# A change to a kernel

A Trainium2 kernel in raw Bass. Each change is traced through the code before it is run; then its result is given, and at the end why.

## The inputs

From the reference program:

~~~python
D_MODEL = 1024
BATCH = 1
SEQ = 256
DEPTH = 2
N_MEM = 256
EPS = 1e-6
MOBA_HEADS = 8
MOBA_HEAD_DIM = 64
MOBA_BLOCK = 256
MOBA_TOPK = 3
MOBA_Q_CHUNK = 64
A_WIDTH = MOBA_HEADS * MOBA_HEAD_DIM
POOL_WINDOWS = (2, 4, 8, 16)
POOL_GROUP = 128
POOL_WIDTH = POOL_GROUP * len(POOL_WINDOWS)
EV_IN = 3 * A_WIDTH + POOL_WIDTH
EV_MIX = A_WIDTH + POOL_WIDTH
SGU_GROUPS = 4
SGU_GROUP = 128
SGU_CHUNK = 128
SGU_WIDTH = SGU_GROUPS * SGU_GROUP
DN_HEADS = 4
DN_HEAD_DIM = 128
DN_WIDTH = DN_HEADS * DN_HEAD_DIM
DN_CONV = 4
DN_CHUNK = 64
OD_SPLITS = [2 * SGU_WIDTH, 2 * SGU_WIDTH + 3 * DN_WIDTH,
             2 * SGU_WIDTH + 4 * DN_WIDTH, 2 * SGU_WIDTH + 4 * DN_WIDTH + DN_HEADS]
OD_IN = 2 * SGU_WIDTH + 4 * DN_WIDTH + 2 * DN_HEADS
OD_MIX = SGU_WIDTH + DN_WIDTH
XATTN_HEADS = 4
XATTN_HEAD_DIM = D_MODEL // XATTN_HEADS
D_FF = 256 * ((8 * D_MODEL // 3 + 255) // 256)
FFN_CONV = 3
N_EVEN = (DEPTH + 1) // 2
N_ODD = DEPTH // 2
RET_HEADS = 4
RET_DK = 256
NSA_HD = 64
def setup_inputs(seed=0):
    out = dict(first_inputs(seed))
    for name, value in second_inputs(seed + 1).items():
        if name != "x":
            out[name + "_2"] = value
    return out
def setup_inputs(seed=0):
    import zlib
    import numpy as np
    out = dict(_drawn_inputs(seed))
    spreads = {}
    factors = {'mem_norm': 8.0,
     'norm_xattn': 8.0,
     'sgu_ln_g': 8.0,
     'sgu_ln_b': 8.0,
     'sgu_b': 6.03,
     'dn_norm_g': 6.533,
     'norm_mix_g_2': 5.153,
     'cmp_pos_k_2': 8.0,
     'cmp_pos_v_2': 8.0,
     'norm_ffn_g_2': 5.214,
     'norm_final_g_2': 5.466}
    for name, (base, spread) in spreads.items():
        noise = np.random.default_rng([zlib.crc32(name.encode()), seed]).standard_normal(out[name].shape)
        drawn = base * np.exp(spread * noise) if base else spread * noise
        out[name] = __import__('jax').numpy.asarray(drawn.astype(out[name].dtype))
    for name, factor in factors.items():
        out[name] = (out[name] * factor).astype(out[name].dtype)
    return out
~~~

## The kernel

This version passes the check below. Parts that the changes do not touch are left out, as marked.

~~~python
from contextlib import ExitStack
import math
import numpy as np
import concourse.bass as bass
from concourse import mybir
F32 = mybir.dt.float32
F32R = mybir.dt.float32r
ALU = mybir.AluOpType
ACT = mybir.ActivationFunctionType
AX = mybir.AxisListType
P = 128
SEQ = 256
TT = SEQ // P
D = 1024
KT = D // P
EPS = 1e-6
# ... lines 17 to 29 left out
CMP_LEN, CMP_STRIDE = 32, 16
N_CMP = (SEQ - CMP_LEN) // CMP_STRIDE + 1
# ... lines 32 to 38 left out
HELD = 4
# ... lines 40 to 49 left out
def constants():
# ... lines 51 to 61 left out
        for lo, hi, k0, q0 in ((0, 256, 0, 0), (256, 384, 128, 128)):
# ... lines 63 to 74 left out
    end = np.arange(N_CMP) * CMP_STRIDE + CMP_LEN - 1
# ... lines 76 to 110 left out
        self.full, self.empty = full, empty
        self.used = [0] * len(full)
        self.uses = {}
    def take(self, pe, key, b):
        n = self.used[b]
        assert key not in self.uses, key
        self.uses[key] = (b, n)
        self.used[b] += 1
        if n:
            pe.wait_ge(self.empty[b], n)
    def wait_full(self, eng, key):
        b, n = self.uses[key]
        eng.wait_ge(self.full[b], n + 1)
    def wait_emptied(self, eng, key):
        b, n = self.uses[key]
        eng.wait_ge(self.empty[b], n + 1)
class Steps:
    def __init__(self, sem, names):
        self.sem, self.names, self.marked = sem, names, 0
    def mark(self, name):
        assert self.names[self.marked % len(self.names)] == name, (name, self.names[self.marked % len(self.names)])
        self.marked += 1
        return self.sem, 1
    def after(self, name, i=0):
        return self.sem, i * len(self.names) + self.names.index(name) + 1
def build(nc, I, consts, out):
    ctx = ExitStack()
    with ctx:
# ... lines 139 to 145 left out
        x_hi = sb("x_hi", [P, KT, SEQ], F32R)
        x_lo = sb("x_lo", [P, KT, SEQ], F32R)
        w_hi = sb("w_hi", [P, HELD, PIECE], F32R)
        w_lo = sb("w_lo", [P, HELD, PIECE], F32R)
        xs = sb("xs", [P, TT, D])
        E = sb("E", [P, 4, 512])
        PT = sb("PT", [P, 2, 512])
        ident = sb("ident", [P, P])
# ... lines 154 to 169 left out
        nothing = sb("nothing", [P, P + PIECE], F32R)
        half = sb("half", [P, 8])
        stats = sb("stats", [P, 8, 6])
        mv = sb("mv", [P, 8, 2])
        small = sb("small", [P, 24, 8])
        wba = sb("wba", [P, KT, 8])
        dn_row = sb("dn_row", [P, 2, 4])
        dn_g = sb("dn_g", [P, P])
# ... lines 178 to 199 left out
        c_level, o = at(o, 6, P)
# ... lines 201 to 223 left out
        d_gate, o = at(o, TT, 512)
        d_cv, o = at(o, 12, SEQ)
# ... lines 226 to 228 left out
        d_kd, o = at(o, 8, P)
        d_A, o = at(o, 8, P)
        d_QK, o = at(o, 8, P)
        o_inv = o
        d_B, o = at(o, 8, P)
        d_U, o = at(o, 8, P)
        d_T, o = at(o, 8, P)
        d_X, o = at(o, 8, P)
        d_state, o = at(o, 4, P)
        assert o <= REGION, o
        d_zu, o2 = at(o_inv, TT, 512)
        d_zv, o2 = at(o2, TT, 512)
        d_lng, o2 = at(o2, 512)
        d_lnb, o2 = at(o2, 512)
        d_ws, o2 = at(o2, 4, P)
        d_wsT, o2 = at(o2, 4, P)
# ... lines 245 to 284 left out
        d_vn = d_cv[:, 8:12, :].rearrange("p a b -> p (a b)").rearrange("p (e n) -> p e n", e=2)
        d_wT, d_u = d_B, d_T
        onehot = [E[:, 0, :], E[:, 1, :]]
        gain_row = xnT[:, 0:4, :].rearrange("p a b -> p (a b)")
        bank = [ctx.enter_context(nc.psum_tensor(f"bank{b}", [P, 512], F32)) for b in range(8)]
        full = [sem(f"bank_full{b}") for b in range(8)]
        empty = [sem(f"bank_empty{b}") for b in range(8)]
# ... lines 292 to 297 left out
        mixed_hi_ready = sem("mixed_hi_ready")
# ... lines 299 to 325 left out
        sgu = sem("sgu_rstd")
        sgu_stats = sem("sgu_stats")
        dn_act = sem("dn_act_steps")
        dn_dve = sem("dn_dve_steps")
        dn_pool = sem("dn_pool_steps")
# ... lines 331 to 457 left out
        def before_norm(key):
# ... lines 459 to 461 left out
            last = {"x": "mix", "f": "xo" if L < 2 else "out"}[key[1]]
# ... lines 463 to 466 left out
                return lambda k: g_both[:, k:k + 1]
            name = {"m": "norm_mix", "x": "norm_xattn", "f": "norm_ffn"}[key[1]] + ("_g_2" if L >= 2 else "")
            r0 = ROWS[name][0] + 8 * (L % 2)
            return lambda k: vecs[:, r0 + k:r0 + k + 1]
        def turned_bank(key, k):
# ... lines 472 to 482 stand in the diff
        xs_table = PT[0:NSA_HEADS, 0, 0:3 * P]
        scratch = nc.dram_tensor("distance_table", (P, NSA_HEADS, 3 * P), F32, kind="Internal").ap()
        class Head:
            def __init__(self, key, seq, ring_at, **kw):
                self.key, self.seq, self.at, self.kw = key, seq, ring_at, kw
        def causal_block1():
            out = []
            for a in range(A_HEADS):
                out.append(Head(("A", a), a, a, cross=False, n_exp=a,
                                q=lambda t, a=a: e_qT[:, a // 2, t * P:(t + 1) * P],
                                k=lambda n, a=a: e_kz[:, a, 0:n], bias=c_causal, gate=None,
                                v=lambda j, a=a: e_vz[:, j, a // 2, (a % 2) * P:(a % 2 + 1) * P],
                                half=(a // 2) % 2, first=a % 2 == 0, last=a % 2 == 1,
# ... lines 496 to 503 left out
        def nsa_heads(i):
            out = []
            for a in range(NSA_HEADS):
                for b, (kk, vv) in enumerate(((n_ks, n_vs), (n_kw, n_vw))):
                    g, par, n = a // 8, a % 2, 2 * a + b
                    out.append(Head(("N", i, n), 16 + i * 32 + n, n, cross=False, n_exp=8 + i * 32 + n,
# ... lines 510 to 514 left out
                                    half=(a // 2) % 2, first=(a % 2 == 0 and b == 0), last=(a % 2 == 1 and b == 1),
# ... lines 516 to 520 left out
        def _(pe):
            mm, tr = nc.tensor.matmul, nc.tensor.transpose
            def unit_at(name):
                return wait_landed(pe, name), 2 * (index[name] % 2)
            x_parts = (x_hi, x_lo)
# ... lines 526 to 544 left out
            def split_channel_major(name, x_hi, x_lo, key=None, second_half=None):
                b0 = 2 * (index[name] % 2)
                for p in range(PIECES):
# ... lines 548 to 554 left out
                    if p == 2 and second_half:
                        second_half()
# ... lines 557 to 559 left out
                    for k in range(4):
# ... lines 561 to 563 left out
                        stop = kh == 1 and k == 3 and (c % 2 == 1 or name not in AFTER_NORM)
                        m = mm(out_, view(w_hi)[:, k, :], x_hi[:, 4 * kh + k, :], start=start, stop=False)
                        if k == 0:
                            m.then_inc(piece_started, 1)
                        mm(out_, view(w_hi)[:, k, :], x_lo[:, 4 * kh + k, :], start=False, stop=False)
# ... lines 569 to 575 stand in the diff
                for k in range(KT):
                    if k == 2 and second_half:
                        second_half()
                    if k == 4 and after:
                        after()
# ... lines 581 to 586 stand in the diff
                        m = mm(bank[b0 + t][:, :], hi, view(w_hi), start=k == 0, stop=False)
                        if t == 0:
                            m.then_inc(piece_started, 1)
                        mm(bank[b0 + t][:, :], hi, view(w_lo), start=False, stop=False)
                        m = mm(bank[b0 + t][:, :], lo, view(w_hi), start=False, stop=k == KT - 1)
                        if k == KT - 1:
                            m.then_inc(full[b0 + t], 1)
            def rows_projection(tag, n_units, x_hi, x_lo, tiles, ready, before_last=None):
# ... lines 595 to 597 left out
                for u in range(n_units):
                    name = f"{tag}{u}"
                    ready(u)
                    for p in range(pieces(name)):
# ... lines 602 to 607 left out
                        for t in range(TT):
                            b = 2 * t + n
                            hi, lo = x_hi[:, kt, t * P:(t + 1) * P], x_lo[:, kt, t * P:(t + 1) * P]
# ... lines 611 to 633 left out
            def token_major(name, xT, c0=0, n=512, width=512, finish=True, banks=None, **kw):
                if name in SPLIT:
                    return split_token_major(name, *xT, **kw)
                s, b0 = unit_at(name)
                w = ring[:, s, 0:KT * width].rearrange("p (k n) -> p k n", k=KT)
                for t in range(TT):
                    b = banks[t] if banks else b0 + t
                    B.take(pe, (name, "t", t), b)
                    for k in range(KT):
                        m = mm(bank[b][:, 0:n], xT[:, k, t * P:(t + 1) * P], w[:, k, c0:c0 + n],
                               start=k == 0, stop=k == KT - 1)
                    m.then_inc(full[b], 1)
                if finish:
                    unit_done()
# ... lines 648 to 691 left out
            def values(hd):
# ... lines 693 to 706 left out
                first = kw["first"]
                if kw["extra"] is not None:
# ... lines 709 to 712 left out
                    first = False
# ... lines 714 to 813 left out
            for g in range(SGU_G):
                m = tr(bank[5][:, g * P:(g + 1) * P], d_ws[:, g, :], ident[:, :])
# ... lines 816 to 821 left out
            m.then_inc(full[4], 1)
            token_major("odg", x_parts)
            def token_major_heads(n, c0, b0):
                for t in range(TT):
                    B.take(pe, (n, t), b0 + t)
# ... lines 827 to 832 stand in the diff
            B.wait_emptied(pe, "wsT")
            for t in range(TT):
                B.take(pe, ("sgu", t), 6 + t)
                for g in range(SGU_G):
                    m = mm(bank[6 + t][:, g * P:(g + 1) * P], d_wsT[:, g, :], d_zv[:, t, g * P:(g + 1) * P], start=True, stop=True)
                m.then_inc(full[6 + t], 1)
            pe.wait_ge(*DA.after("silu2"))
            token_major_heads("vN", 8, 2)
            pe.wait_ge(*DV.after("squares"))
# ... lines 842 to 847 left out
            pe.wait_ge(*DV.after("g"))
# ... lines 849 to 852 left out
            for n, src, step in (("rowa", d_U, "diag_a"), ("rowb", d_T, "diag_b")):
                pe.wait_ge(*DV.after(step))
# ... lines 855 to 858 left out
            for n, c0, b0 in (("kk", 4, 0), ("kq", 0, 2)):
                for t in range(TT):
                    B.take(pe, (n, t), b0 + t)
                    for a in range(4):
                        m = mm(bank[b0 + t][:, a * P:(a + 1) * P], d_cv[:, 4 + a, t * P:(t + 1) * P],
# ... lines 864 to 875 stand in the diff
                        m = mm(bank[4 + t][:, a * P:(a + 1) * P], d_B[:, c, :], d_U[:, c, :], start=True, stop=True)
# ... lines 877 to 894 stand in the diff
                    m = mm(bank[4 + t][:, a * P:(a + 1) * P], d_kb[:, c, :], d_U[:, c, :], start=True, stop=True)
                m.then_inc(full[4 + t], 1)
                B.take(pe, ("u", t), 6 + t)
                for a in range(4):
# ... lines 899 to 941 stand in the diff
                L = 2 + i
                key, ffn_key = f"{L}m", f"{L}f"
                channel_major(f"{L}qr0", x_parts, key=key, second_half=lambda: turn_h(key, 1))
                channel_major(f"{L}qr1", x_parts)
                spread_rstd(key)
                for j in range(2):
                    channel_major(f"{L}kr{j}", x_parts)
                for j in range(4):
                    token_major(f"{L}vr{j}", x_parts)
                pe.wait_ge(rotated, i * 8 + 8)
                for a in range(RET_HEADS):
                    b = 4 + a % 2
                    B.take(pe, ("rs", L, a), b)
                    for lo, hi, k0, q0 in ((0, 256, 0, 0), (256, 384, P, P)):
# ... lines 956 to 1069 left out
        def _(sp):
# ... lines 1071 to 1093 left out
            def load_constants():
                for dst, name in ((c_pool.rearrange("p a b c -> p (a b c)"), "pool"), (c_causal, "causal"), (c_cum, "cum"),
# ... lines 1096 to 1098 left out
                    sp.dma_start(dst, consts[:, c:c + w]).then_inc(const_loads, 16)
                c = CONST["level0"][0]
                sp.dma_start(c_level.rearrange("p a b -> p (a b)"), consts[:, c:c + 6 * P]).then_inc(const_loads, 16)
                sp.dma_start(e_poolw, I["pool_w"][0].rearrange("g c d -> c g d")).then_inc(const_loads, 16)
                sp.dma_start(wba[:, :, :], I["od_w_in"][0][:, 3072:3080].rearrange("(k p) n -> p k n", p=P)).then_inc(const_loads, 16)
                sp.dma_start(dn_row[:, 0, :], I["dn_dt_bias"].broadcast_to([P, 4])).then_inc(const_loads, 16)
                sp.dma_start(dn_row[:, 1, :], I["dn_a_log"].broadcast_to([P, 4])).then_inc(const_loads, 16)
                sp.dma_start(dn_g[:, :], I["dn_norm_g"].broadcast_to([P, P])).then_inc(const_loads, 16)
                assert CONST_LOADS == 16
            for n, (name, halves) in enumerate(units):
# ... lines 1109 to 1112 left out
                for dst, src in halves:
                    sp.dma_start(dst(n % RING), src).then_inc(landed[n % RING], 16)
# ... lines 1115 to 1120 left out
        def _(pool):
            tt, ts = nc.gpsimd.tensor_tensor, nc.gpsimd.tensor_scalar
# ... lines 1123 to 1126 left out
            def reciprocal_rms(key):
                pool.wait_ge(ms_ready, RMS.index(key) + 1)
                if key == "mem":
                    tt(rstd2[:, :], ms2[:, :], half[:, 0:2], ALU.pow).then_inc(rstd_ready, 1)
# ... lines 1131 to 1134 left out
                else:
                    tt(rstd[:, :], ms[:, :], half[:, 0:2], ALU.pow).then_inc(rstd_ready, 1)
            def remainders(*names, first=0, end=None):
                for name in names:
                    for p in range(first, end or pieces(name)):
                        pool.wait_ge(w_hi_ready, first_piece[name] + (p + 1))
                        src, view = piece_of(name, index[name] % RING, p)
                        tt(view(w_lo), src, view(w_hi), ALU.subtract).then_inc(w_lo_ready, 1)
# ... lines 1143 to 1154 left out
            def ffn(L):
                remainders(f"{L}up0")
                reciprocal_rms(f"{L}f")
                remainders(*[f"{L}up{j}" for j in range(1, FF_UNITS)], *[f"{L}down{j}" for j in range(DOWN_UNITS)])
            ffn(0)
            remainders("ozu")
            reciprocal_rms("1m")
            nc.gpsimd.memset(d_xp[:, :, 0:DN_CONV - 1], 0.0)
            nc.gpsimd.memset(d_state, 0.0).then_inc(*DP.mark("zero_xp"))
            remainders("ozv", "odq", "odk")
            pool.wait_ge(*SG.after("stats"))
            ts(mv[:, 0:2, 1], mv[:, 0:2, 1], EPS, None, ALU.add)
            pool.drain()
            tt(mv[:, 0:2, 1], mv[:, 0:2, 1], half[:, 0:2], ALU.pow).then_inc(*sgu_pool.mark("rstd"))
# ... lines 1169 to 1186 stand in the diff
            for i in range(2):
                L = 2 + i
                remainders(f"{L}qr0")
                if i == 0:
                    reciprocal_rms("leave")
                    remainders(f"{L}qr1")
                    reciprocal_rms(f"{L}m")
                else:
                    reciprocal_rms(f"{L}m")
                    remainders(f"{L}qr1")
                remainders(f"{L}kr0", f"{L}kr1", f"{L}vr0")
                remainders(f"{L}vr1", f"{L}vr2", f"{L}vr3", f"{L}gr0")
                for r in range(8):
# ... lines 1200 to 1206 left out
                    tt(mv[:, r:r + 1, 1], mv[:, r:r + 1, 1], half[:, 0:1], ALU.pow).then_inc(gn_rstd, 1)
# ... lines 1208 to 1223 left out
        def _(act):
            A = nc.scalar.activation
            def copy(o, i_, **kw):
                return A(o, i_, ACT.Copy, **kw)
            def round_weights(name, first=0, end=None):
                if name not in SPLIT:
                    return
                s = wait_landed(act, name)
                for p in range(first, end or pieces(name)):
                    if first_piece[name] or p >= HELD:
                        act.wait_ge(piece_started, first_piece[name] + (p - HELD + 2))
                    src, view = piece_of(name, s, p)
                    copy(view(w_hi), src).then_inc(w_hi_ready, 1)
            def mixed_high(*name):
                for t in range(TT):
                    for q in range(2):
                        B.wait_full(act, (*name, t, q))
                        copy(x_hi[:, 4 * q:4 * q + 4, t * P:(t + 1) * P],
                             bank[4 + 2 * t + q][:, :].rearrange("p (a b) -> p a b", a=4)).then_inc(mixed_hi_ready, 1)
            def high_x(key, ks):
                z, g = NORMS.index(key), gains(key)
                for k in ks:
                    half_key, src = turned_bank(key, k)
                    B.wait_full(act, half_key)
                    copy(x_hi[:, k, :], src, scale=g(k)).then_inc(x_hi_ready, 1)
# ... lines 1249 to 1263 left out
            def exps(hd):
                kw, r = hd.kw, hd.at % 4
                if kw["cross"]:
# ... lines 1267 to 1269 left out
                    A(E[:, r, SEQ:512], bank[b][:, SEQ:512], ACT.Exp, bias=nmax[:, r, 1:2],
                      accum_out=sums[:, r, 1:2]).then_inc(empty[b], 1)
                else:
                    B.wait_emptied(act, (hd.key, "S"))
                    A(E[:, r, 0:P], E[:, r, 0:P], ACT.Exp, bias=nmax[:, r, 0:1], scale=-1.0, accum_out=sums[:, r, 0:1])
                    A(E[:, r, P:384], E[:, r, P:384], ACT.Exp, bias=nmax[:, r, 1:2], scale=-1.0,
                      accum_out=sums[:, r, 1:2]).then_inc(exp_ready, 1)
# ... lines 1277 to 1322 left out
            def ffn_conv(L):
# ... lines 1324 to 1336 left out
                for j in range(FF_UNITS):
# ... lines 1338 to 1344 left out
                    A(bank[4 + j % 2][:, :], f_y[j % 2][:, 0:2, :].rearrange("p a b -> p (a b)"), ACT.Silu).then_inc(ff_act, 1)
# ... lines 1346 to 1350 left out
            def load_block2():
                act.dma_start(gain_row, I["final_norm"].rearrange("(o n) -> o n", o=1).broadcast_to([P, D])).then_inc(gain_loads, 16)
                for dst, name in ((c_cos, "cos"), (c_sin, "sin"), (c_decay.rearrange("p a b -> p (a b)"), "decay"),
                                  (c_cmp.rearrange("p a b -> p (a b)"), "cmpmask")):
                    c, w = CONST[name]
                    act.dma_start(dst, consts[:, c:c + w]).then_inc(block2_loads, 16)
# ... lines 1357 to 1364 left out
            act.dma_start(d_lng, I["sgu_ln_g"].broadcast_to([P, 512])).then_inc(params_loaded, 16)
            act.dma_start(d_lnb, I["sgu_ln_b"].broadcast_to([P, 512])).then_inc(params_loaded, 16)
# ... lines 1367 to 1371 left out
            def silu(j):
                act.wait_ge(*DV.after(f"conv{j}"))
                v = d_cv[:, 4 * j:4 * j + 4, :]
                A(v, v, ACT.Silu).then_inc(*DA.mark(f"silu{j}"))
# ... lines 1376 to 1385 left out
            m.then_inc(*DA.mark("beta"))
            act.wait_ge(*DV.after("shifted"))
            A(small[:, 1, :], small[:, 0, :], ACT.Abs).then_inc(*DA.mark("abs"))
# ... lines 1389 to 1392 left out
            A(small[:, 3, :], small[:, 2, :], ACT.Ln, bias=1.0).then_inc(*DA.mark("softplus"))
            B.wait_full(act, "gc")
            copy(small[:, 6:8, :].rearrange("p a b -> p (a b)"), bank[5][:, 0:16])
            A(small[:, 8:10, :].rearrange("p a b -> p (a b)"), bank[5][:, 16:32], ACT.Exp).then_inc(empty[5], 1)
            B.wait_emptied(act, "ss")
            A(small[:, 10:12, :].rearrange("p a b -> p (a b)"), small[:, 20:22, :].rearrange("p a b -> p (a b)"),
              ACT.Ln).then_inc(*DA.mark("rates"))
            act.wait_ge(*DV.after("logs"))
            A(small[:, 16:19, :].rearrange("p a b -> p (a b)"), small[:, 16:19, :].rearrange("p a b -> p (a b)"),
              ACT.Exp).then_inc(*DA.mark("factors"))
            act.wait_ge(*DV.after("shift_a"))
            for c in range(8):
                m = A(d_A[:, c, :], d_A[:, c, :], ACT.Exp, bias=small[:, 14, c:c + 1], scale=-1.0)
            m.then_inc(*DA.mark("decay_a"))
            act.wait_ge(*DV.after("shift_b"))
            for c in range(8):
                m = A(d_QK[:, c, :], d_QK[:, c, :], ACT.Exp, bias=small[:, 15, c:c + 1])
            m.then_inc(*DA.mark("decay_b"))
            eye = ident[:, :].rearrange("p (o n) -> p o n", o=1).broadcast_to([P, 8, P])
            for t in range(TT):
                B.wait_full(act, ("rowa", t))
# ... lines 1414 to 1428 stand in the diff
            for i in range(2):
                L = 2 + i
                first_unit(f"{L}qr0", f"{L}m")
                for name in ("qr1", "kr0", "kr1", "vr0"):
                    round_weights(f"{L}{name}")
# ... lines 1434 to 1438 left out
                def retention_high(a):
                    for t in range(TT):
                        B.wait_full(act, ("rT", L, a, t))
                        copy(rt_hi[:, 4 * a:4 * a + 4, t * P:(t + 1) * P],
# ... lines 1443 to 1471 left out
                for t in range(TT):
                    B.wait_full(act, (f"{L}kv_c", "t", t))
                    copy(n_vw[:, t, :, 64:P], bank[4 + t][:, 0:P].rearrange("p (a b) -> p a b", a=2), scale=rstd[:, t:t + 1])
                    A(n_gate[:, t, :], bank[4 + t][:, P:P + 48], ACT.Sigmoid, scale=rstd[:, t:t + 1]).then_inc(empty[4 + t], 1)
                round_weights(f"{L}qn0", 0, HELD - 1)
                act.wait_ge(*ND.after("x", i))
                for j in range(2):
                    B.wait_full(act, ("hid", L, j))
                    A(n_hid[j], bank[6][0:2 * N_CMP, 0:256], ACT.Gelu_apprx_tanh).then_inc(empty[6], 1)
# ... lines 1481 to 1495 left out
                A(n_pc[:, :, :, 0:N_CMP].rearrange("p t a n -> p (t a) n"), n_pc[:, :, :, 0:N_CMP].rearrange("p t a n -> p (t a) n"),
                  ACT.Exp).then_inc(*NA.mark("exp"))
# ... lines 1498 to 1522 left out
            act.dma_start(gain_row, I["norm_final_g_2"].rearrange("(o n) -> o n", o=1).broadcast_to([P, D])).then_inc(gain_loads, 16)
        @block.vector
        def _(dve):
            tt, ts, stt = nc.vector.tensor_tensor, nc.vector.tensor_scalar, nc.vector.scalar_tensor_tensor
            drain = nc.vector.drain
            def spread(v, *shape):
                return v.rearrange("p (n o) -> p n o", o=1).broadcast_to([v.shape[0], v.shape[1], shape[0]])
            def two(v):
                return v.rearrange("p (a n) -> p a n", a=1).broadcast_to([v.shape[0], 2, v.shape[1]])
            def mean_square(src, dst):
# ... lines 1533 to 1541 left out
                stt(dst, h_mv[:, :, 1], EPS, dst, ALU.add, ALU.add).then_inc(ms_ready, 1)
            def add_half(key, n):
                for t, k in enumerate(before_norm(key)[n]):
# ... lines 1545 to 1547 left out
                    tt(v, bank[b][:, :], v, ALU.add).then_inc(empty[b], 1)
            def low_x(key, ks):
                z, g = NORMS.index(key), gains(key)
                for k in ks:
                    half_key, src = turned_bank(key, k)
                    dve.wait_ge(x_hi_ready, KT * z + k + 1)
                    stt(x_lo[:, k, :], src, g(k), x_hi[:, k, :], ALU.mult, ALU.subtract).then_inc(empty[4 + k % 4], 1)
# ... lines 1555 to 1570 left out
            def evacuate_split(key, where):
                B.wait_full(dve, key)
                b = B.uses[key][0]
                hi, lo = x_hi[where], x_lo[where]
                src = bank[b][:, :].rearrange("p (a b) -> p a b", a=hi.shape[1])
                nc.vector.tensor_copy(hi, src)
                drain()
                tt(lo, src, hi, ALU.subtract).then_inc(empty[b], 1)
            def split_memory():
                drain()
                for q in range(2):
                    nc.vector.tensor_copy(mem_hi[:, 4 * q:4 * q + 4, :], memT[:, 4 * q:4 * q + 4, :])
                drain()
                for q in range(2):
                    m = tt(mem_lo[:, 4 * q:4 * q + 4, :], memT[:, 4 * q:4 * q + 4, :], mem_hi[:, 4 * q:4 * q + 4, :], ALU.subtract)
                m.then_inc(mem_split, 1)
            def evacuate_turned(*name, i=0):
# ... lines 1588 to 1594 stand in the diff
            def finish():
                for n in range(2):
                    for t in range(TT):
                        B.wait_full(dve, ("3down", t, n))
                        v = h[:, t, n * 512:(n + 1) * 512]
                        tt(v, bank[2 * t + n][:, :], v, ALU.add).then_inc(empty[2 * t + n], 1)
# ... lines 1601 to 1604 left out
                for n in range(2):
                    for t in range(TT):
                        v = h[:, t, n * 512:(n + 1) * 512]
                        stt(v, v, rstd[:, t:t + 1], gain_row[:, n * 512:(n + 1) * 512], ALU.mult, ALU.mult).then_inc(h_done, 1)
# ... lines 1609 to 1644 left out
            def evacuate(key, dst):
# ... lines 1646 to 1650 left out
                nc.vector.tensor_copy(dst, src).then_inc(empty[b], 1)
            dve.wait_ge(first_loads, FIRST_LOADS * 16)
            def evacuate_scaled(key, dst, scale=1.0):
                b = B.uses[key][0]
                B.wait_full(dve, key)
                stt(dst, bank[b][:, :].rearrange("p (a b) -> p a b", a=2), scale, two(R_b[:, :]), ALU.mult, ALU.mult).then_inc(empty[b], 1)
# ... lines 1657 to 1670 left out
            for t in range(TT):
                ts(xs[:, t, :], i_mem[:, t, :], rstd2[:, t:t + 1], None, ALU.mult).then_inc(xs_ready, 1)
# ... lines 1673 to 1801 left out
            tt(d_wsT, bank[5][:, :].rearrange("p (a b) -> p a b", a=4),
               c_upper.rearrange("p (o n) -> p o n", o=1).broadcast_to([P, 4, P]), ALU.mult).then_inc(empty[5], 1)
# ... lines 1804 to 1810 left out
            m.then_inc(*DV.mark("vn"))
            B.wait_emptied(dve, ("ozu", "t", 1))
            b0 = ROWS["sgu_b"][0]
            for t in range(TT):
                B.wait_full(dve, ("sgu", t))
# ... lines 1816 to 1819 left out
            dve.wait_ge(*DA.after("silu1"))
            tt(d_sq, d_cv[:, 0:8, :], d_cv[:, 0:8, :], ALU.mult).then_inc(*DV.mark("squares"))
# ... lines 1822 to 1824 left out
            dve.wait_ge(*DA.after("beta"))
# ... lines 1826 to 1829 left out
            nc.vector.tensor_copy(small[:, 22, 0:1], small[:, 0, 0:1]).then_inc(*DV.mark("shifted"))
            dve.wait_ge(*DA.after("softplus"))
            stt(small[:, 4, :], small[:, 0, :], 0.0, small[:, 3, :], ALU.max, ALU.add)
            drain()
            stt(pair(4), pair(4), -1.0, small[:, 19:20, 0:4].broadcast_to([P, 2, 4]), ALU.mult, ALU.mult).then_inc(*DV.mark("g"))
            B.wait_full(dve, "ss")
            ts(small[:, 20:22, :].rearrange("p a b -> p (a b)"), bank[4][:, 0:16], EPS, None, ALU.add).then_inc(empty[4], 1)
            dve.wait_ge(*DA.after("rates"))
# ... lines 1838 to 1850 left out
            nc.vector.tensor_copy(small[:, 22, 0:1], small[:, 15, 0:1]).then_inc(*DV.mark("logs"))
            eye = ident[:, :].rearrange("p (o n) -> p o n", o=1).broadcast_to([P, 8, P])
            for dst, s, step in ((d_U, 12, "diag_a"), (d_T, 13, "diag_b")):
                tt(dst, eye, spread(S(s), P), ALU.mult).then_inc(*DV.mark(step))
            for dst, n, mask, op, step in ((d_A, "rowa", c_dmask, ALU.add, "shift_a"), (d_QK, "rowb", c_dmask_t, ALU.subtract, "shift_b")):
                for t in range(TT):
                    B.wait_full(dve, (n, t))
                    tt(dst[:, 4 * t:4 * t + 4, :], bank[6 + t][:, :].rearrange("p (a b) -> p a b", a=4),
                       mask.rearrange("p (o n) -> p o n", o=1).broadcast_to([P, 4, P]), op).then_inc(empty[6 + t], 1)
                drain()
                nc.vector.tensor_copy(small[:, 22, 0:1], small[:, 15, 0:1]).then_inc(*DV.mark(step))
            dve.wait_ge(*DA.after("factors"))
            tt(S(16), S(16), S(5), ALU.mult)
            drain()
            for t in range(TT):
# ... lines 1866 to 1868 left out
                tt(d_kd[:, 4 * t:4 * t + 4, :], src, spread(small[:, 17, 4 * t:4 * t + 4], P), ALU.mult).then_inc(empty[t], 1)
                B.wait_full(dve, ("vN", t))
                tt(d_vb[:, 4 * t:4 * t + 4, :], bank[2 + t][:, :].rearrange("p (a b) -> p a b", a=4),
                   spread(small[:, 5, 4 * t:4 * t + 4], P), ALU.mult).then_inc(empty[2 + t], 1)
            dve.wait_ge(*DA.after("decay_a"))
            for t in range(TT):
                B.wait_full(dve, ("kk", t))
                for a in range(4):
                    c = 4 * t + a
                    m = stt(d_A[:, c, :], bank[t][:, a * P:(a + 1) * P], small[:, 5, c:c + 1], d_A[:, c, :], ALU.mult, ALU.mult)
                m.then_inc(empty[t], 1)
            drain()
            nc.vector.tensor_copy(small[:, 22, 0:1], small[:, 15, 0:1]).then_inc(*DV.mark("A"))
            dve.wait_ge(*DA.after("decay_b"))
            for t in range(TT):
                B.wait_full(dve, ("kq", t))
                v = d_QK[:, 4 * t:4 * t + 4, :]
                tt(v, bank[2 + t][:, :].rearrange("p (a b) -> p a b", a=4), v, ALU.mult).then_inc(empty[2 + t], 1)
# ... lines 1887 to 1944 stand in the diff
            def leave_block1():
                dve.wait_ge(rstd_ready, RMS.index("leave") + 1)
                dve.wait_ge(gain_loads, 16)
                for t in range(TT):
                    for n in range(2):
                        v = h[:, t, n * 512:(n + 1) * 512]
                        stt(v, v, rstd[:, t:t + 1], gain_row[:, n * 512:(n + 1) * 512], ALU.mult, ALU.mult)
                drain()
                mean_square(h, ms2[:, :])
            for i in range(2):
# ... lines 1955 to 1964 left out
                for r in range(8):
# ... lines 1966 to 1969 left out
                    for n, table in enumerate((R_cos, R_sin)):
                        dst = E[:, 2 * (r % 2) + n, :].rearrange("p (a b) -> p a b", a=2)
# ... lines 1972 to 1974 left out
                    dst = (r_qT if r < 4 else r_kT)[:, 2 * (r % 4):2 * (r % 4) + 2, :]
# ... lines 1976 to 1978 left out
                    tt(dst[:, 1, :], xc[:, 1, :], xsn[:, 0, :], ALU.add).then_inc(rotated, 1)
# ... lines 1980 to 1983 left out
                def retention_low(a):
                    for t in range(TT):
# ... lines 1986 to 1988 left out
                        tt(rt_lo[where], bank[4 + t][:, :].rearrange("p (a b) -> p a b", a=4), rt_hi[where],
                           ALU.subtract).then_inc(empty[4 + t], 1)
                for a in range(RET_HEADS):
# ... lines 1992 to 1997 left out
                    for t, r, b, o in tiles:
# ... lines 1999 to 2001 left out
                        ts(o, bank[b][:, :], mv[:, r, 0:1], mv[:, r, 1:2], ALU.subtract, ALU.mult).then_inc(empty[b], 1)
# ... lines 2003 to 2131 left out
~~~

## The check

Each version is built for the chip and then run in the instruction-level simulator with its race detector on. The run must end, and the outputs must be finite and agree with the reference within bounds. A version can fail by a data race, a semaphore race, a deadlock, NaN or inf, wrong values, a read of memory that it has not written, or a refusal by the build. The simulator fills memory that was never written with NaN and refuses most reads of bytes that still belong to an earlier tile.

## Change 1, to the kernel above

~~~diff
--- before.py
+++ after.py
@@ -472,11 +472,10 @@
             return (key, "hT", k), bank[4 + k % 4][:, 0:SEQ]
         B = Banks(full, empty)
         sgu_pool = Steps(sgu, ["rstd"])
-        DA = Steps(dn_act, ["silu0", "silu1", "silu2", "beta", "abs", "softplus", "rates", "factors", "decay_a", "decay_b", "eye"])
+        DA = Steps(dn_act, ["silu0", "silu1", "silu2", "beta", "abs", "softplus", "rates", "factors", "decay_a", "decay_b", "eye", "osq0", "osq1"])
         DV = Steps(dn_dve, ["conv0", "conv1", "conv2", "vn", "squares", "shifted", "g", "logs", "diag_a", "diag_b",
-                            "shift_a", "shift_b", "A", "QK"] + [f"T{v}" for v in range(6)]
-                   + [f"{s}{c}" for c in range(4) for s in ("vnew", "state")] + ["osq", "d_out"])
-        DP = Steps(dn_pool, ["zero_xp", "zero_vn", "B0", "B1", "B2", "B3", "B4", "B5", "orstd"])
+                            "shift_a", "shift_b", "A", "QK", "o0", "d_out0", "o1", "d_out1"])
+        DP = Steps(dn_pool, ["zero_xp", "zero_vn", "gate"] + [f"B{v}{t}" for v in range(6) for t in range(TT)] + ["orstd0", "orstd1"])
         SG = Steps(sgu_stats, ["stats"])
         ND = Steps(nsa_dve, ["x", "cz", "pc"])
         NA = Steps(nsa_act, ["exp"])
@@ -569,7 +568,7 @@
                         m = mm(out_, view(w_lo)[:, k, :], x_hi[:, 4 * kh + k, :], start=False, stop=stop)
                     if c % 2 and kh:
                         m.then_inc(full[b], 1)
-            def split_token_major(name, x_hi, x_lo, key=None, second_half=None, after=None):
+            def split_token_major(name, x_hi, x_lo, key=None, second_half=None, after=None, made=None):
                 b0 = 2 * (index[name] % 2)
                 for t in range(TT):
                     B.take(pe, (name, "t", t), b0 + t)
@@ -581,6 +580,8 @@
                     split_piece(name, k)
                     if key:
                         x_ready(key, k)
+                    if made:
+                        B.wait_emptied(pe, made(k))
                     view = piece_of(name, 0, k)[1]
                     for t in range(TT):
                         hi, lo = x_hi[:, k, t * P:(t + 1) * P], x_lo[:, k, t * P:(t + 1) * P]
@@ -827,6 +828,14 @@
                     for a in range(4):
                         m = tr(bank[b0 + t][:, a * P:(a + 1) * P], d_cv[:, c0 + a, t * P:(t + 1) * P], ident[:, :])
                     m.then_inc(full[b0 + t], 1)
+            def turn_dmix(k0, banks):
+                for k, b in zip((k0, k0 + 1), banks):
+                    B.take(pe, ("dmixT", k), b)
+                    for t in range(TT):
+                        if k == 0:
+                            B.wait_emptied(pe, ("sgu", t))
+                        m = tr(bank[b][:, t * P:(t + 1) * P], xs[:, t, k * P:(k + 1) * P], ident[:, :])
+                    m.then_inc(full[b], 1)
             pe.wait_ge(*DA.after("silu1"))
             token_major_heads("kN", 4, 0)
             pe.wait_ge(*DV.after("vn"))
@@ -864,12 +873,12 @@
                                d_cv[:, c0 + a, t * P:(t + 1) * P], start=True, stop=True)
                     m.then_inc(full[b0 + t], 1)
             for v in range(6):
-                pe.wait_ge(*DP.after(f"B{v}"))
-                if v:
-                    pe.wait_ge(*DV.after(f"T{v - 1}"))
-                else:
-                    pe.wait_ge(*DA.after("eye"))
-                for t in range(TT):
+                for t in range(TT):
+                    pe.wait_ge(*DP.after(f"B{v}{t}"))
+                    if v:
+                        B.wait_emptied(pe, ("YT", v - 1, t))
+                    elif t == 0:
+                        pe.wait_ge(*DA.after("eye"))
                     B.take(pe, ("X", v, t), 4 + t)
                     for a in range(4):
                         c = 4 * t + a
@@ -877,18 +886,22 @@
                     m.then_inc(full[4 + t], 1)
                 for t in range(TT):
                     B.wait_emptied(pe, ("X", v, t))
+                    if v:
+                        B.wait_emptied(pe, ("Y", v - 1, t))
+                    B.take(pe, ("YT", v, t), 0 + t)
+                    for a in range(4):
+                        c = 4 * t + a
+                        m = mm(bank[t][:, a * P:(a + 1) * P], d_T[:, c, :], d_X[:, c, :], start=True, stop=True)
+                    m.then_inc(full[t], 1)
                     B.take(pe, ("Y", v, t), 6 + t)
                     for a in range(4):
                         c = 4 * t + a
                         m = mm(bank[6 + t][:, a * P:(a + 1) * P], d_X[:, c, :], d_T[:, c, :], start=True, stop=True)
                     m.then_inc(full[6 + t], 1)
-                    B.take(pe, ("YT", v, t), 0 + t)
-                    for a in range(4):
-                        c = 4 * t + a
-                        m = mm(bank[t][:, a * P:(a + 1) * P], d_T[:, c, :], d_X[:, c, :], start=True, stop=True)
-                    m.then_inc(full[t], 1)
-            pe.wait_ge(*DV.after("T5"))
-            for t in range(TT):
+                if v in (2, 3):
+                    turn_dmix(2 * (v - 2), (2, 3))
+            for t in range(TT):
+                B.wait_emptied(pe, ("YT", 5, t))
                 B.take(pe, ("wT", t), 4 + t)
                 for a in range(4):
                     c = 4 * t + a
@@ -899,43 +912,41 @@
                     c = 4 * t + a
                     m = mm(bank[6 + t][:, a * P:(a + 1) * P], d_U[:, c, :], d_vb[:, c, :], start=True, stop=True)
                 m.then_inc(full[6 + t], 1)
-            for t in range(TT):
-                B.wait_emptied(pe, ("wT", t))
             pe.wait_ge(*DV.after("QK"))
             for c in range(4):
                 t, e = c // 2, c % 2
                 if c:
-                    pe.wait_ge(*DV.after(f"state{c - 1}"))
-                B.take(pe, ("ws", c), 0)
+                    B.wait_emptied(pe, ("kv", c - 1))
+                if e == 0:
+                    B.wait_emptied(pe, ("wT", t))
+                B.take(pe, ("ws", c), 4)
                 for a in range(4):
-                    m = mm(bank[0][:, a * P:(a + 1) * P], d_wT[:, 4 * t + a, :], d_state[:, a, :], start=True, stop=True)
-                m.then_inc(full[0], 1)
-                B.take(pe, ("o1", c), 1)
+                    m = mm(bank[4][:, a * P:(a + 1) * P], d_wT[:, 4 * t + a, :], d_state[:, a, :], start=True, stop=True)
+                m.then_inc(full[4], 1)
+                B.take(pe, ("o1", c), 5)
                 for a in range(4):
-                    m = mm(bank[1][:, a * P:(a + 1) * P], d_cv[:, a, t * P:(t + 1) * P], d_state[:, a, :], start=True, stop=True)
-                m.then_inc(full[1], 1)
-                pe.wait_ge(*DV.after(f"vnew{c}"))
-                B.take(pe, ("kv", c), 3)
+                    m = mm(bank[5][:, a * P:(a + 1) * P], d_cv[:, a, t * P:(t + 1) * P], d_state[:, a, :], start=True, stop=True)
+                m.then_inc(full[5], 1)
+                B.wait_emptied(pe, ("ws", c))
+                B.take(pe, ("kv", c), 7)
                 for a in range(4):
-                    m = mm(bank[3][:, a * P:(a + 1) * P], d_kd[:, 4 * t + a, :], d_vn[:, e, a * P:(a + 1) * P], start=True, stop=True)
-                m.then_inc(full[3], 1)
-                B.take(pe, ("o2", c), 2)
+                    m = mm(bank[7][:, a * P:(a + 1) * P], d_kd[:, 4 * t + a, :], d_vn[:, e, a * P:(a + 1) * P], start=True, stop=True)
+                m.then_inc(full[7], 1)
+                B.take(pe, ("o2", c), 6)
                 for a in range(4):
-                    m = mm(bank[2][:, a * P:(a + 1) * P], d_QK[:, 4 * t + a, :], d_vn[:, e, a * P:(a + 1) * P], start=True, stop=True)
-                m.then_inc(full[2], 1)
-            pe.wait_ge(*DV.after("d_out"))
-            for t in range(TT):
-                for q in range(2):
-                    b = 4 + 2 * t + q
-                    B.take(pe, ("dmixT", t, q), b)
-                    for k in range(4):
-                        m = tr(bank[b][:, k * P:(k + 1) * P], xs[:, t, (4 * q + k) * P:(4 * q + k + 1) * P], ident[:, :])
-                    m.then_inc(full[b], 1)
-            for t in range(TT):
-                for q in range(2):
-                    B.wait_emptied(pe, ("dmixT", t, q))
-            for j in range(2):
-                token_major(f"1mix{j}", x_parts)
+                    m = mm(bank[6][:, a * P:(a + 1) * P], d_QK[:, 4 * t + a, :], d_vn[:, e, a * P:(a + 1) * P], start=True, stop=True)
+                m.then_inc(full[6], 1)
+            def turn_d_out():
+                for t in range(TT):
+                    pe.wait_ge(*DV.after(f"d_out{t}"))
+                    for k in range(4, 8):
+                        if t == 0:
+                            B.take(pe, ("dmixT", k), k)
+                        m = tr(bank[k][:, t * P:(t + 1) * P], xs[:, t, k * P:(k + 1) * P], ident[:, :])
+                        if t:
+                            m.then_inc(full[k], 1)
+            token_major("1mix0", x_parts, after=turn_d_out, made=lambda k: ("dmixT", k))
+            token_major("1mix1", x_parts)
             cross(1)
             ffn(1, f_hi, f_lo)
             for i in range(2):
@@ -1169,18 +1180,27 @@
             remainders("odv", "odg")
             B.wait_full(pool, ("vN", 1))
             nc.gpsimd.memset(d_vn.rearrange("p e n -> p (e n)"), 0.0).then_inc(*DP.mark("zero_vn"))
+            for t in range(TT):
+                B.wait_emptied(pool, ("odg", "t", t))
+                v = d_gate[:, t, :].rearrange("p (a b) -> p a b", a=4)
+                m = tt(v, v, dn_g[:, :].rearrange("p (o n) -> p o n", o=1).broadcast_to([P, 4, P]), ALU.mult)
+            m.then_inc(*DP.mark("gate"))
             pool.wait_ge(*DV.after("A"))
             for v in range(6):
-                if v:
-                    for t in range(TT):
+                for t in range(TT):
+                    if v:
                         B.wait_full(pool, ("X", v - 1, t))
-                m = tt(d_B, d_A, c_level[:, v:v + 1, :].broadcast_to([P, 8, P]), ALU.mult)
-                m.then_inc(*DP.mark(f"B{v}"))
-            pool.wait_ge(*DV.after("osq"))
-            ts(small[:, 22, :], small[:, 22, :], 1.0 / P, EPS, ALU.mult, ALU.add)
-            pool.drain()
-            tt(small[:, 22, :], small[:, 22, :], half[:, :], ALU.pow).then_inc(*DP.mark("orstd"))
-            remainders("1mix0", "1mix1", "1xkv0", "1xkv1", "1xkv2")
+                    w = np.s_[:, 4 * t:4 * t + 4, :]
+                    tt(d_B[w], d_A[w], c_level[:, v:v + 1, :].broadcast_to([P, 4, P]), ALU.mult).then_inc(*DP.mark(f"B{v}{t}"))
+            remainders("1mix0", end=HELD - 1)
+            for t in range(TT):
+                pool.wait_ge(*DA.after(f"osq{t}"))
+                w = np.s_[:, 22, 4 * t:4 * t + 4]
+                ts(small[w], small[w], 1.0 / P, EPS, ALU.mult, ALU.add)
+                pool.drain()
+                tt(small[w], small[w], half[:, 0:4], ALU.pow).then_inc(*DP.mark(f"orstd{t}"))
+            remainders("1mix0", first=HELD - 1)
+            remainders("1mix1", "1xkv0", "1xkv1", "1xkv2")
             reciprocal_rms("1x")
             remainders("1xkv3", "1xq0", "1xq1", "1xo0", "1xo1")
             ffn(1)
@@ -1414,15 +1434,28 @@
                 B.wait_full(act, ("rowb", t))
             copy(d_U, eye)
             copy(d_T, eye).then_inc(*DA.mark("eye"))
+            def high_dmix(ks):
+                for k in ks:
+                    B.wait_full(act, ("dmixT", k))
+                    b = B.uses[("dmixT", k)][0]
+                    copy(x_hi[:, k, :], bank[b][:, 0:SEQ]).then_inc(mixed_hi_ready, 1)
             for v in range(6):
                 for t in range(TT):
                     evacuate(("X", v, t), d_X[:, 4 * t:4 * t + 4, :])
+                if v in (3, 4):
+                    high_dmix((2 * (v - 3), 2 * (v - 3) + 1))
             for t in range(TT):
                 evacuate(("wT", t), d_wT[:, 4 * t:4 * t + 4, :])
                 evacuate(("u", t), d_u[:, 4 * t:4 * t + 4, :])
             round_weights("1mix0", 0, HELD - 1)
-            mixed_high("dmixT")
-            round_weights("1mix0", HELD - 1)
+            for t in range(TT):
+                act.wait_ge(*DV.after(f"o{t}"))
+                for a in range(4):
+                    m = A(d_A[:, 4 * t + a, :], xs[:, t, 512 + a * P:512 + (a + 1) * P], ACT.Square, accum_out=small[:, 22, 4 * t + a:4 * t + a + 1])
+                m.then_inc(*DA.mark(f"osq{t}"))
+            round_weights("1mix0", HELD - 1, HELD + 1)
+            high_dmix(range(4, 8))
+            round_weights("1mix0", HELD + 1)
             round_weights("1mix1")
             cross(1)
             ffn_conv(1)
@@ -1588,7 +1621,7 @@
                 for t in range(TT):
                     for q in range(2):
                         B.wait_full(dve, (*name, t, q))
-                        dve.wait_ge(mixed_hi_ready, 4 * i + 2 * t + q + 1)
+                        dve.wait_ge(mixed_hi_ready, 4 + 4 * i + 2 * t + q + 1)
                         v = np.s_[:, 4 * q:4 * q + 4, t * P:(t + 1) * P]
                         tt(x_lo[v], bank[4 + 2 * t + q][:, :].rearrange("p (a b) -> p a b", a=4), x_hi[v],
                            ALU.subtract).then_inc(empty[4 + 2 * t + q], 1)
@@ -1887,58 +1920,54 @@
             drain()
             nc.vector.tensor_copy(small[:, 22, 0:1], small[:, 15, 0:1]).then_inc(*DV.mark("QK"))
             dve.wait_ge(*DA.after("eye"))
+            def low_dmix(ks):
+                for k in ks:
+                    b = B.uses[("dmixT", k)][0]
+                    dve.wait_ge(mixed_hi_ready, k + 1)
+                    tt(x_lo[:, k, :], bank[b][:, 0:SEQ], x_hi[:, k, :], ALU.subtract).then_inc(empty[b], 1)
             for v in range(6):
                 for t in range(TT):
-                    B.wait_full(dve, ("Y", v, t))
-                    B.wait_full(dve, ("YT", v, t))
-                    for dst, b in ((d_T, 6 + t), (d_U, t)):
+                    for n, dst, b in (("YT", d_U, t), ("Y", d_T, 6 + t)):
+                        B.wait_full(dve, (n, v, t))
                         w = dst[:, 4 * t:4 * t + 4, :]
                         tt(w, w, bank[b][:, :].rearrange("p (a b) -> p a b", a=4), ALU.subtract).then_inc(empty[b], 1)
-                drain()
-                nc.vector.tensor_copy(small[:, 22, 0:1], small[:, 15, 0:1]).then_inc(*DV.mark(f"T{v}"))
+                if v in (3, 4):
+                    low_dmix((2 * (v - 3), 2 * (v - 3) + 1))
+                drain()
             dve.wait_ge(*DP.after("zero_vn"))
-            for t in range(TT):
-                B.wait_emptied(dve, ("u", t))
+            dve.wait_ge(*DP.after("gate"))
+            def d_out(t):
+                dve.wait_ge(*DP.after(f"orstd{t}"))
+                for a in range(4):
+                    o = xs[:, t, 512 + a * P:512 + (a + 1) * P]
+                    m = stt(o, o, small[:, 22, 4 * t + a:4 * t + a + 1], d_gate[:, t, a * P:(a + 1) * P], ALU.mult, ALU.mult)
+                m.then_inc(*DV.mark(f"d_out{t}"))
             for c in range(4):
                 t, e = c // 2, c % 2
                 lo, hi = 64 * e, 64 * e + 64
+                B.wait_emptied(dve, ("u", t))
                 B.wait_full(dve, ("ws", c))
-                tt(d_vn[lo:hi, e, :], d_u[lo:hi, 4 * t:4 * t + 4, :].rearrange("p a b -> p (a b)"), bank[0][lo:hi, :],
-                   ALU.subtract).then_inc(empty[0], 1)
-                drain()
-                nc.vector.tensor_copy(small[:, 22, 0:1], small[:, 15, 0:1]).then_inc(*DV.mark(f"vnew{c}"))
+                tt(d_vn[lo:hi, e, :], d_u[lo:hi, 4 * t:4 * t + 4, :].rearrange("p a b -> p (a b)"), bank[4][lo:hi, :],
+                   ALU.subtract).then_inc(empty[4], 1)
+                B.wait_full(dve, ("kv", c))
+                for a in range(4):
+                    m = stt(d_state[:, a, :], d_state[:, a, :], small[:, 8 + e, 4 * t + a:4 * t + a + 1], bank[7][:, a * P:(a + 1) * P],
+                            ALU.mult, ALU.add)
+                m.then_inc(empty[7], 1)
                 B.wait_full(dve, ("o1", c))
-                tt(d_state, d_state, spread(small[:, 8 + e, 4 * t:4 * t + 4], P), ALU.mult)
                 o = xs[lo:hi, t, 512:1024]
-                tt(o.rearrange("p (a b) -> p a b", a=4), bank[1][lo:hi, :].rearrange("p (a b) -> p a b", a=4),
-                   spread(small[lo:hi, 18, 4 * t:4 * t + 4], P), ALU.mult).then_inc(empty[1], 1)
-                drain()
-                B.wait_full(dve, ("kv", c))
-                tt(d_state, bank[3][:, :].rearrange("p (a b) -> p a b", a=4), d_state, ALU.add).then_inc(empty[3], 1)
-                drain()
-                nc.vector.tensor_copy(small[:, 22, 0:1], small[:, 15, 0:1]).then_inc(*DV.mark(f"state{c}"))
+                tt(o.rearrange("p (a b) -> p a b", a=4), bank[5][lo:hi, :].rearrange("p (a b) -> p a b", a=4),
+                   spread(small[lo:hi, 18, 4 * t:4 * t + 4], P), ALU.mult).then_inc(empty[5], 1)
+                drain()
                 B.wait_full(dve, ("o2", c))
-                tt(o, bank[2][lo:hi, :], o, ALU.add).then_inc(empty[2], 1)
-            drain()
-            for t in range(TT):
-                tt(d_A[:, 4 * t:4 * t + 4, :].rearrange("p a b -> p (a b)"), xs[:, t, 512:1024], xs[:, t, 512:1024], ALU.mult)
-            drain()
-            nc.vector.tensor_reduce(small[:, 22, :], d_A, AX.X, ALU.add).then_inc(*DV.mark("osq"))
-            gain = dn_g[:, :].rearrange("p (o n) -> p o n", o=1).broadcast_to([P, 4, P])
-            dve.wait_ge(*DP.after("orstd"))
-            for t in range(TT):
-                B.wait_emptied(dve, ("odg", "t", t))
-                o = xs[:, t, 512:1024].rearrange("p (a b) -> p a b", a=4)
-                tt(o, o, spread(small[:, 22, 4 * t:4 * t + 4], P), ALU.mult)
-            drain()
-            for t in range(TT):
-                o = xs[:, t, 512:1024].rearrange("p (a b) -> p a b", a=4)
-                tt(o, o, gain, ALU.mult)
-            drain()
-            for t in range(TT):
-                m = tt(xs[:, t, 512:1024], xs[:, t, 512:1024], d_gate[:, t, :], ALU.mult)
-            m.then_inc(*DV.mark("d_out"))
-            evacuate_turned("dmixT")
+                tt(o, bank[6][lo:hi, :], o, ALU.add).then_inc(empty[6], 1)
+                drain()
+                if e:
+                    nc.vector.tensor_copy(small[:, 23, 4 + t:5 + t], small[:, 23, 2:3]).then_inc(*DV.mark(f"o{t}"))
+                if c == 2:
+                    d_out(0)
+            d_out(1)
+            low_dmix(range(4, 8))
             split_memory()
             cross(1)
             ffn_conv(1)
~~~

### Trace

1. The hunks in order.
 - Steps lists: DA gains osq0/osq1, DV drops T*/vnew*/state*/osq, DP splits B into B{v}{t} and adds gate and orstd{t}.
 - split_token_major gains `made`, a per-k wait before x_hi/x_lo are used.
 - turn_dmix transposes xs columns 0:512 into banks 2, 3.
 - The PE inverse loop runs per t, with YT before Y.
 - The PE recurrence moves to banks 4, 5, 7, 6. turn_d_out uses banks 4 to 7 inside 1mix0.
 - Pool: gate multiply, per-t d_B, remainders of 1mix0 in two parts, per-t orstd.
 - ACT: high_dmix, Square with accum_out into small row 22, rounding in three parts.
 - evacuate_turned: count offset 4.
 - DVE: low_dmix, reordered recurrence, d_out(t).

2. Do the marks follow the lists? DVE after QK: c=1 marks o0; c=2 runs d_out(0), marking d_out0; c=3 marks o1; then d_out(1) marks d_out1. Pool: zero_vn, gate, B00, B01, ..., B51, orstd0, orstd1. ACT: eye, osq0, osq1. All three match, so no assert fires there.

3. Inverse loop, v=0. PE waits B00 and "eye", and X(0,0) reads d_B and d_U into bank 4. ACT evacuates to d_X. YT goes to bank 0, then Y to bank 6. DVE subtracts bank 0 from d_U after YT is full; X, the only earlier reader of that d_U, precedes YT on PE, and the Trainium skill's tensor engine page says MATMULs start and complete in program order. d_T is rewritten only after Y is full, which follows YT, its other reader.

4. v=1: X(1,t) waits `B.wait_emptied(pe, ("YT", v - 1, t))`, the increment on the d_U write. YT(1,t) waits Y(0,t) emptied, the increment on the d_T write. DVE's own read of d_T/d_U in the next trip is behind the kept `drain()`. Pool overwrites d_B half t only after X(v-1,t) is full. ACT overwrites d_X at X(v,t), which PE issues after both Y(v-1). Each removed T{v} wait has its substitute.

5. After v=5: d_u is d_T. Can ACT write u over an unfinished d_T? `B.take(pe, ("u", t), 6 + t)` waits for Y(5,t) emptied, which is the last d_T write. d_wT is d_B, whose last reader X(5,t) precedes wT on PE. No overlap remains.

6. Early transposes. After v=2 PE takes banks 2, 3 (prior use kq, emptied before QK). xs[:, t, 0:512] comes from the sgu lines, partly left out; independently of where their increment sits, PE has by then waited on YT emptied by DVE, which comes later on the DVE queue. At ACT v=3, after X(3), it writes x_hi[:,0:2]; odg's reads of x_hi precede dmixT on PE. DVE after its v=3 waits mixed_hi_ready 1, 2, writes x_lo and empties banks 2, 3.

7. Does PE stall in a circle there? After its v=3 it takes bank 2 for dmixT 2 and waits for dmixT 0 emptied. DVE needs Y(3), already issued, and ACT needs X(3) and dmixT 0/1, already issued. At v=4 ACT and DVE handle 2, 3 the same way. No cycle.

8. Recurrence, c=0: ws in bank 4 after wT0 emptied; o1 in bank 5 after wT1; kv in bank 7 after u1; o2 in bank 6 after u0. kv waits ws emptied, the increment on the d_vn write. DVE updates d_state after kv is full, so ws and o1 have finished reading it. c=1: PE waits kv 0 emptied, whose increment is on the fourth stt. DVE's reread of d_state comes after the drains of trip 0. c=2 rewrites d_vn[0:64, 0]; DVE consumed o2(0) before that, so both readers are done. c=3 repeats with e=1.

9. New stt operands: d_state in SBUF, scalar small row 8+e, bank 7: only one PSUM tensor. In d_out, xs and d_gate both start at partition 0, so the quadrant hang rule of the Trainium skill's vector engine page is not met. The gate product runs on Pool, SBUF only.

10. Gate ordering: Pool waits odg emptied and marks gate; DVE waits gate. odg used banks 0/1 or 2/3, retaken by kN or vN before vN is full, so that wait cannot block. For dn_g, Pool is behind vN full, which is behind DV "vn". DVE's const_loads wait is in lines left out; c_upper is used by it earlier.

11. Row 22: the DVE scratch writes to small[:,22,0:1] end at QK. ACT's Square waits o{t}, after them on DVE. It fills columns 4t to 4t+3 through accum_out and writes d_A; Pool's last d_A read (B5) lies behind X(5), hence behind ws. Pool waits osq{t}, with a drain between ts and pow. DVE waits orstd{t} before scaling xs, so Square has read xs by then.

12. The o{t} mark copies `small[:, 23, 2:3]` to `small[:, 23, 4 + t:5 + t]`. Who wrote row 23 column 2? No printed line does. The writer, if any, is in the left-out lines, so this stays open; the value itself is consumed by nothing printed.

13. 1mix0 pipeline. ACT rounds pieces 0 to 2, then both Squares, then 3 and 4. Piece 4 needs piece_started fp+2, meaning piece 1 has started. PE pieces 0, 1 need w_lo 0, 1 (Pool before orstd) and dmixT 0, 1 emptied. Piece 3 needs Pool's second remainders, after orstd1, which needs only o1. At k=4 turn_d_out waits d_out0/1, then fills banks 4 to 7, emptied by ws, o1, o2, kv of c=3. ACT then does high_dmix(4..7), DVE low_dmix, and made(4) opens. Piece 5 is rounded afterwards, needing fp+3, already reached. No cycle. 1mix0's own banks, 0/1 or 2/3, were emptied at v=5 or v=4.

14. mixed_hi_ready now rises by 8 here instead of 4. Later evacuate_turned calls must have used i≥1 to sit above the old 4; i=1 now waits 4+4+1=9. That count agrees.

15. Weighing: every traced handoff has a wait on the producing write, and no cycle appears. The riskiest write is ACT's u over d_T, closed by the take of bank 6+t behind Y(5,t). What remains is the unseen writer of small[:,23,2]; were it missing, the first failure would be an unwritten read. The forecast is a pass.

Verdict before the run: it passes the check (chance of passing: 77 in 100).

### Result

The version passed the check.

## Why change 1 passed

A near version failed with a data race:

~~~text
PsumBankConflict: PSUM bank conflict (core 0): DVE READ(bank4) and the earlier Activation READ(bank4) both use PSUM bank 4, partitions 0-31, and nothing orders them: the earlier instruction is Activation instruction #1166 and engine DVE is only synchronized with Activation instructions through #1162.
Prior Instruction I-20056 : ACT Activation wait:S[bank_full4]>=64 out=[dt.float32r@x_hi_set:[[2048, 128], [256, 4], [1, 128]]] in=[dt.float32@bank4_set:[[512, 128], [1, 512]], 0, 1, 0] func=ActivationFunctionType.Copy  update:S[mixed_hi_ready]++1
[cut]
~~~

From that version to this one:

~~~diff
--- before.py
+++ after.py
@@ -1622,5 +1622,5 @@
                     for q in range(2):
                         B.wait_full(dve, (*name, t, q))
-                        dve.wait_ge(mixed_hi_ready, 4 * i + 2 * t + q + 1)
+                        dve.wait_ge(mixed_hi_ready, 4 + 4 * i + 2 * t + q + 1)
                         v = np.s_[:, 4 * q:4 * q + 4, t * P:(t + 1) * P]
                         tt(x_lo[v], bank[4 + 2 * t + q][:, :].rearrange("p (a b) -> p a b", a=4), x_hi[v],
~~~

The easiest place to break is a counter that other calls share. `mixed_high("dmixT")` raised `mixed_hi_ready` four times; `high_dmix` raises it once per `k`, eight in all. In the near version, later `evacuate_turned` calls still count from the old base.

The line that keeps this right is `dve.wait_ge(mixed_hi_ready, 4 + 4 * i + 2 * t + q + 1)`. With i=1, t=0, q=0 it waits for 9, the first increment after the eight. The near version waited for 5, which `high_dmix` had already reached, so DVE could read the bank while ACT was still copying it. Both engines wait only for the bank to be full, and that does not order them against each other.

The near run reports that pair: DVE reading bank 4 against an ACT Copy that updates `mixed_hi_ready`. Its `x_hi` output, 4 blocks of 128, has `mixed_high`'s form, not the 256-column row of `high_dmix`. The DVE instruction is likely `evacuate_turned`'s `tt`; the message does not print it, and the later calls are left out.

The deciding rule is in the message: two engines on one PSUM bank and partitions must be ordered. The Trainium skill's PSUM page agrees, counting reads against reads as collisions. The new `low_dmix` waits for `k + 1`, which matches `high_dmix`'s own order. Chip behaviour: not run.

The trace in hindsight. The forecast was right. Step 14 decided it: eight increments instead of four, and 9 for i=1. That i is at least 1 later is a guess, since those calls are left out; the pass supports it.

Step 11, "lies behind X(5)", is false: B5's read of `d_A` comes before X(5), which waits for B5. Step 13, "which needs only o1", is false: `orstd1` waits for `osq1`, and `o1` follows `d_out(0)`, which needs `orstd0`. Still no cycle.

Step 6 passed over the printed `B.wait_emptied(pe, ("sgu", t))`. Steps 6 and 10 lean partly on left-out lines. Step 12's doubt is settled: the simulator found no unwritten read of `small[:, 23, 2:3]`.

To carry over. When a change alters how often a shared semaphore is raised in one phase, recompute the threshold of every later wait on it, and check that a PSUM bank read by two engines is still ordered by that wait.
